# Prologue start-up: projection-weight staging slots, load order on the sync queue, and tensor-engine warm-up matmuls

A Trainium2 kernel in raw Bass, reviewed for correctness before it was run.

## The reference

~~~python
import math
import jax
import jax.numpy as jnp
from jax import lax
import numpy as np
D_MODEL = 1024
BATCH = 1
SEQ = 512
DEPTH = 1
DEC_BATCH = 8
DEC_SEQ = 4
PAST_LEN = 512
PAGE_SIZE = 128
ATTN_W = D_MODEL // 2
POOL_W = D_MODEL - ATTN_W
HEAD_DIM = 64
QK_HEAD = 2 * HEAD_DIM
VAL_DIM = 2 * HEAD_DIM
N_HEADS = ATTN_W // VAL_DIM
QK_W = N_HEADS * QK_HEAD
POOL_WINDOWS = (2, 4, 8, 16)
N_POOL_GROUPS = len(POOL_WINDOWS)
POOL_GROUP_W = POOL_W // N_POOL_GROUPS
POOL_BUF = max(POOL_WINDOWS) - 1
IN_W = POOL_W + 2 * QK_W + N_HEADS * VAL_DIM
MIX_W = POOL_W + N_HEADS * VAL_DIM
N_EXPERTS = 32
TOP_K = 4
D_FF = D_MODEL
SWIGLU_LIMIT = 7.0
SWIGLU_ALPHA = 1.702
EXPERT_BLOCK = 128
Q_BLOCK = 128
RMS_EPS = 1e-6
NEG_INF = -1e30
kernel_name = 'hymba_pool_diffattn_moe_step'
def _rmsnorm(x, g):
    xf = x.astype(jnp.float32)
    y = xf * lax.rsqrt(jnp.mean(xf * xf, axis=-1, keepdims=True) + RMS_EPS)
    return (y * g.astype(jnp.float32)).astype(x.dtype)
def _pool_mix(u_ext, pos0, n_out, pool_w, pool_scale):
    B, L, _ = u_ext.shape
    ug = u_ext.astype(jnp.float32).reshape(B, L, N_POOL_GROUPS, POOL_GROUP_W)
    cs = jnp.cumsum(ug, axis=1)
    pos = (pos0 + jnp.arange(L)).astype(jnp.float32)
    diffs = []
    for g, w in enumerate(POOL_WINDOWS):
        c = cs[:, :, g]
        c_prev = jnp.pad(c, ((0, 0), (w, 0), (0, 0)))[:, :L]
        cnt = jnp.minimum(float(w), pos + 1.0)
        diffs.append((c - c_prev) / cnt[None, :, None] - ug[:, :, g])
    d = jnp.stack(diffs, axis=2)[:, L - n_out:]
    out = jnp.einsum('btgc,gce->btge', d.astype(pool_w.dtype), pool_w)
    return (out.reshape(B, n_out, POOL_W) * pool_scale).astype(u_ext.dtype)
def _diff_attn_block(q, qpos, k, v, kpos, slopes, lam):
    s = jnp.einsum('bqhcd,bkhcd->bhcqk', q, k, preferred_element_type=jnp.float32) * (HEAD_DIM ** -0.5)
    dist = (qpos[:, None] - kpos[None, :]).astype(jnp.float32)
    s = s - slopes[None, :, None, None, None] * dist
    s = jnp.where(dist >= 0.0, s, NEG_INF)
    p = jax.nn.softmax(s, axis=-1)
    a = p[:, :, 0] - lam * p[:, :, 1]
    return jnp.einsum('bhqk,bkhe->bqhe', a.astype(v.dtype), v, preferred_element_type=jnp.float32)
def _diff_attention(q, k, v, qpos, kpos, slopes, lam):
    B, T = q.shape[0], q.shape[1]
    qb = Q_BLOCK if T % Q_BLOCK == 0 else T
    nb = T // qb
    qs = q.reshape(B, nb, qb, N_HEADS, 2, HEAD_DIM).swapaxes(0, 1)
    ps = qpos.reshape(nb, qb)
    out = lax.map(lambda a: _diff_attn_block(a[0], a[1], k, v, kpos, slopes, lam), (qs, ps))
    return out.swapaxes(0, 1).reshape(B, T, N_HEADS, VAL_DIM)
def _moe(h, router_w, router_b, w1, b1, w2, b2):
    N, D = h.shape
    logits = jnp.matmul(h, router_w, preferred_element_type=jnp.float32) + router_b.astype(jnp.float32)
    top_v, top_e = lax.top_k(logits, TOP_K)
    gates = jax.nn.softmax(top_v, axis=-1)
    A = N * TOP_K
    e_flat = top_e.reshape(A)
    g_flat = gates.reshape(A)
    tok_flat = jnp.arange(A, dtype=jnp.int32) // TOP_K
    order = jnp.argsort(e_flat)
    e_sorted = e_flat[order]
    counts = jnp.bincount(e_flat, length=N_EXPERTS)
    padded = (counts + EXPERT_BLOCK - 1) // EXPERT_BLOCK * EXPERT_BLOCK
    starts = jnp.cumsum(counts) - counts
    pad_ends = jnp.cumsum(padded)
    pad_starts = pad_ends - padded
    dest = pad_starts[e_sorted] + jnp.arange(A, dtype=jnp.int32) - starts[e_sorted]
    n_blocks = -(-A // EXPERT_BLOCK) + N_EXPERTS
    P = n_blocks * EXPERT_BLOCK
    row_tok = jnp.full((P,), N, jnp.int32).at[dest].set(tok_flat[order])
    row_gate = jnp.zeros((P,), jnp.float32).at[dest].set(g_flat[order])
    block_e = jnp.minimum(jnp.searchsorted(pad_ends, jnp.arange(n_blocks, dtype=jnp.int32) * EXPERT_BLOCK, side='right'), N_EXPERTS - 1)
    h_pad = jnp.concatenate([h, jnp.zeros((1, D), h.dtype)], axis=0)
    xb = h_pad[row_tok].reshape(n_blocks, EXPERT_BLOCK, D)
    def expert_block(args):
        xe, e = args
        a = xe @ w1[e] + b1[e]
        glu = jnp.minimum(a[:, 0::2], SWIGLU_LIMIT)
        lin = jnp.clip(a[:, 1::2], -SWIGLU_LIMIT, SWIGLU_LIMIT)
        act = glu * jax.nn.sigmoid(SWIGLU_ALPHA * glu) * (lin + 1.0)
        return act @ w2[e] + b2[e]
    yb = lax.map(expert_block, (xb, block_e)).reshape(P, D)
    y = jnp.zeros((N + 1, D), jnp.float32).at[row_tok].add(yb.astype(jnp.float32) * row_gate[:, None])
    return y[:N].astype(h.dtype)
def _layer(x, pos0, pool_prefix, k_prefix, v_prefix, lambda_init,
           norm1_g, w_in, pool_w, pool_scale, lq1, lk1, lq2, lk2, subln_g,
           w_out, norm2_g, router_w, router_b, w1, b1, w2, b2):
    B, T, D = x.shape
    xn = _rmsnorm(x, norm1_g)
    z = xn @ w_in
    u = z[..., :POOL_W]
    q = z[..., POOL_W:POOL_W + QK_W].reshape(B, T, N_HEADS, 2, HEAD_DIM)
    k_new = z[..., POOL_W + QK_W:POOL_W + 2 * QK_W].reshape(B, T, N_HEADS, QK_HEAD)
    v_new = z[..., POOL_W + 2 * QK_W:].reshape(B, T, N_HEADS, VAL_DIM)
    u_ext = u if pool_prefix is None else jnp.concatenate([pool_prefix.astype(u.dtype), u], axis=1)
    pool_pos0 = pos0 - (u_ext.shape[1] - T)
    pool_out = _pool_mix(u_ext, pool_pos0, T, pool_w, pool_scale)
    new_pool = u_ext[:, u_ext.shape[1] - POOL_BUF:]
    k_all = k_new if k_prefix is None else jnp.concatenate([k_prefix.astype(k_new.dtype), k_new], axis=1)
    v_all = v_new if v_prefix is None else jnp.concatenate([v_prefix.astype(v_new.dtype), v_new], axis=1)
    Lk = k_all.shape[1]
    qpos = pos0 + jnp.arange(T, dtype=jnp.int32)
    kpos = jnp.arange(Lk, dtype=jnp.int32)
    slopes = jnp.exp2(-8.0 * (jnp.arange(N_HEADS, dtype=jnp.float32) + 1.0) / N_HEADS)
    f32 = jnp.float32
    lam = (jnp.exp(jnp.sum(lq1.astype(f32) * lk1.astype(f32)))
           - jnp.exp(jnp.sum(lq2.astype(f32) * lk2.astype(f32))) + lambda_init)
    o = _diff_attention(q, k_all.reshape(B, Lk, N_HEADS, 2, HEAD_DIM), v_all, qpos, kpos, slopes, lam)
    o = (_rmsnorm(o, subln_g) * (1.0 - lambda_init)).astype(x.dtype).reshape(B, T, N_HEADS * VAL_DIM)
    mix = jnp.concatenate([pool_out, o], axis=-1) @ w_out
    h = x + mix
    ff = _moe(_rmsnorm(h, norm2_g).reshape(B * T, D), router_w, router_b, w1, b1, w2, b2)
    h = h + ff.reshape(B, T, D)
    return h, new_pool, k_new, v_new
def setup_inputs(seed: int = 0) -> dict:
    key = jax.random.key(seed)
    ks = jax.random.split(key, 26)
    f32 = jnp.float32
    n_pages = PAST_LEN // PAGE_SIZE
    n_used = DEC_BATCH * n_pages
    n_phys = n_used + max(1, n_used // 4)
    def nrm(k, shape, s):
        return jax.random.normal(k, shape, f32) * s
    page_table = jax.random.permutation(ks[5], n_phys)[:n_used].reshape(DEC_BATCH, n_pages).astype(jnp.int32)
    return {
        'x_prompt': nrm(ks[0], (BATCH, SEQ, D_MODEL), 1.0),
        'x_sample': nrm(ks[1], (DEC_BATCH, DEC_SEQ, D_MODEL), 1.0),
        'state_pool': nrm(ks[2], (DEPTH, DEC_BATCH, POOL_BUF, POOL_W), 1.0),
        'cache_k': nrm(ks[3], (DEPTH, n_phys, PAGE_SIZE, N_HEADS, QK_HEAD), 1.0),
        'cache_v': nrm(ks[4], (DEPTH, n_phys, PAGE_SIZE, N_HEADS, VAL_DIM), 1.0),
        'page_table': page_table,
        'norm1_g': 1.0 + nrm(ks[6], (DEPTH, D_MODEL), 0.02),
        'w_in': nrm(ks[7], (DEPTH, D_MODEL, IN_W), D_MODEL ** -0.5),
        'pool_w': nrm(ks[8], (DEPTH, N_POOL_GROUPS, POOL_GROUP_W, POOL_GROUP_W), POOL_GROUP_W ** -0.5),
        'pool_scale': 1.0 + nrm(ks[9], (DEPTH, POOL_W), 0.1),
        'lambda_q1': nrm(ks[10], (DEPTH, HEAD_DIM), 0.1),
        'lambda_k1': nrm(ks[11], (DEPTH, HEAD_DIM), 0.1),
        'lambda_q2': nrm(ks[12], (DEPTH, HEAD_DIM), 0.1),
        'lambda_k2': nrm(ks[13], (DEPTH, HEAD_DIM), 0.1),
        'subln_g': 1.0 + nrm(ks[14], (DEPTH, VAL_DIM), 0.02),
        'w_out': nrm(ks[15], (DEPTH, MIX_W, D_MODEL), MIX_W ** -0.5),
        'norm2_g': 1.0 + nrm(ks[16], (DEPTH, D_MODEL), 0.02),
        'router_w': nrm(ks[17], (DEPTH, D_MODEL, N_EXPERTS), D_MODEL ** -0.5),
        'router_b': nrm(ks[18], (DEPTH, N_EXPERTS), 0.01),
        'w1': nrm(ks[19], (DEPTH, N_EXPERTS, D_MODEL, 2 * D_FF), D_MODEL ** -0.5),
        'b1': nrm(ks[20], (DEPTH, N_EXPERTS, 2 * D_FF), 0.01),
        'w2': nrm(ks[21], (DEPTH, N_EXPERTS, D_FF, D_MODEL), D_FF ** -0.5),
        'b2': nrm(ks[22], (DEPTH, N_EXPERTS, D_MODEL), 0.01),
        'normf_g': 1.0 + nrm(ks[23], (D_MODEL,), 0.02),
    }
def reference(x_prompt, x_sample, state_pool, cache_k, cache_v, page_table,
              norm1_g, w_in, pool_w, pool_scale, lambda_q1, lambda_k1, lambda_q2, lambda_k2,
              subln_g, w_out, norm2_g, router_w, router_b, w1, b1, w2, b2, normf_g):
    dec_batch, n_pages = page_table.shape
    past_len = n_pages * cache_k.shape[2]
    hp = x_prompt
    hs = x_sample
    pool_p, pool_s, kp_l, vp_l, ks_l, vs_l = [], [], [], [], [], []
    for l in range(DEPTH):
        lambda_init = 0.8 - 0.6 * math.exp(-0.3 * l)
        params = (norm1_g[l], w_in[l], pool_w[l], pool_scale[l], lambda_q1[l], lambda_k1[l],
                  lambda_q2[l], lambda_k2[l], subln_g[l], w_out[l], norm2_g[l],
                  router_w[l], router_b[l], w1[l], b1[l], w2[l], b2[l])
        hp, pp, kp, vp = _layer(hp, 0, None, None, None, lambda_init, *params)
        k_past = cache_k[l][page_table].reshape(dec_batch, past_len, N_HEADS, QK_HEAD)
        v_past = cache_v[l][page_table].reshape(dec_batch, past_len, N_HEADS, VAL_DIM)
        hs, ps, kss, vss = _layer(hs, past_len, state_pool[l], k_past, v_past, lambda_init, *params)
        pool_p.append(pp)
        pool_s.append(ps)
        kp_l.append(kp)
        vp_l.append(vp)
        ks_l.append(kss)
        vs_l.append(vss)
    y_prompt = _rmsnorm(hp, normf_g)
    y_sample = _rmsnorm(hs, normf_g)
    return (y_prompt, y_sample, jnp.stack(pool_p), jnp.stack(pool_s), jnp.stack(kp_l), jnp.stack(vp_l), jnp.stack(ks_l), jnp.stack(vs_l))
_drawn_inputs = setup_inputs
def setup_inputs(seed=0):
    import zlib
    import numpy as np
    out = dict(_drawn_inputs(seed))
    spreads = {}
    factors = {'lambda_q1': 3.948, 'b1': 8.0, 'b2': 8.0, 'normf_g': 2.903}
    for name, (base, spread) in spreads.items():
        noise = np.random.default_rng([zlib.crc32(name.encode()), seed]).standard_normal(out[name].shape)
        drawn = base * np.exp(spread * noise) if base else spread * noise
        out[name] = jnp.asarray(drawn.astype(out[name].dtype))
    for name, factor in factors.items():
        out[name] = (out[name] * factor).astype(out[name].dtype)
    return out
~~~

## The kernel before

This version passed the check below.

Parts that the change does not touch are left out, as marked.

~~~python
import math
from contextlib import ExitStack
import numpy as np
import concourse.bass as bass
from concourse import mybir
ALU = mybir.AluOpType
ACT = mybir.ActivationFunctionType
F32 = mybir.dt.float32
F32R = mybir.dt.float32r
BF16 = mybir.dt.bfloat16
I32 = mybir.dt.int32
U32 = mybir.dt.uint32
AX = mybir.AxisListType.X
P = 128
D = 1024
SEQ = 512
NB = 8
NS = 4
NTOK = SEQ + NB * NS
TILES = [(0, 128), (128, 128), (256, 128), (384, 128), (512, 32)]
NT = len(TILES)
H = 4
HD = 64
PAST = 512
PAGES = 4
POOLW = 512
BUF = 15
P_STEP = 5 * 64 + 32
NE = 32
TOPK = 4
KT = D // P
EPS = 1e-6
LAMBDA_INIT = 0.2
LIMIT = 7.0
GATED_TOP = 7.0 / (1.0 + math.exp(-1.702 * 7.0))
WINDOWS = (2, 4, 8, 16)
SLOPES = [2.0 ** (-8.0 * (h + 1) / H) for h in range(H)]
MASKED = 1e34
RAW, RAW_OWN, RING = 12, 4, 4
CH = 2048
W1C, W2C = 8, 4
PER = W1C + W2C
PRO = 12
G, TT, TR = 4, 3, 32
CAP = TT * TR
QD = D // G
TW = TT * QD
FIRST = 2
A_V, A_QT, A_KT, A_DIST = 0, 2560, 4736, 6912
A_KN, A_BAND, A_US = 8000, 10560, 12352
A_XN, A_SQ1 = 8000, 9024
A_P, A_A, A_AT, A_ON, A_SQ = 8000, 10048, 11072, 12096, 12608
A_S, A_PT = 10240, 11328
A_H, A_XG, A_Y = 0, 5120, 5888
A_ACT, A_L, A_XT, A_SLOTS, A_Z1 = 6656, 7424, 8192, 8960, 10432
A_G2, A_H2T, A_SQ2, A_RW = 8192, 6144, 9216, 5120
A_RT, A_TRI, A_CUM = 5376, 5888, 10240
A_LAM, A_GSUB = 12864, 13120
ARENA = 13312
FINAL = (4, 0, 1, 2, 3)
OUT_UNITS = ([(0, c) for c in range(4)] + [(1, c) for c in range(4)] + [(3, 0), (3, 1)] + [(2, c) for c in range(4)]
             + [(3, 2), (3, 3)] + [(4, c) for c in range(4)])
W2_BIAS_BANK = (4, 0, 2, 4, 4)
SLOT_H = (0, 1, 3, 4, 2)
C_ID, C_IOTA = 0, 128
C_TOK = C_IOTA + 640
C_NEGM, C_M0, C_M1, C_SLOPE = C_TOK + 5, C_TOK + 6, C_TOK + 7, C_TOK + 8
C_EYE = C_TOK + 9
C_EPS = C_EYE + NE
C_SPARE = C_EPS + 1
C_ROW = C_SPARE + TT
C_G, C_G4, C_P2, C_P3 = C_ROW + 5, C_ROW + 6, C_ROW + 7, C_ROW + 8
NCONST = C_P3 + 1
# ... lines 74 to 128 left out
UNITS = units()
HI_AT = [min(i for i, u in enumerate(UNITS) if u[0] == c) + (2 if c < 7 else -1) for c in range(8)]
LAST_UNIT = [max(i for i, u in enumerate(UNITS) if u[0] == c) + 1 for c in range(8)]
def build(nc, a):
# ... lines 133 to 136 left out
    h2_dram = nc.dram_tensor("h2_rows", [NTOK, D], F32).ap()
    y_dram = nc.dram_tensor("sum_rows", [NTOK, D], F32).ap()
    slots_dram = nc.dram_tensor("slot_table", [TR * NE * TT, 2], F32).ap()
    h2_quarters = h2_dram.rearrange("r (q n) -> (r q) n", q=G)
    y_quarters = y_dram.rearrange("r (q n) -> (r q) n", q=G)
    with ExitStack() as ctx:
        def sb(name, shape, dt=F32):
            return ctx.enter_context(nc.sbuf_tensor(name, shape, dt))
        def sem(name):
            return ctx.enter_context(nc.semaphore(name))
        raw = sb("raw", [P, RAW_OWN, CH])
        halves = ExitStack()
        hi = halves.enter_context(nc.sbuf_tensor("hi", [P, RING, CH], F32R))
        lo = halves.enter_context(nc.sbuf_tensor("lo", [P, RING, CH], F32R))
# ... lines 151 to 184 left out
        ps = ctx.enter_context(nc.psum_tensor("ps", [P, 8, 512], F32))
# ... lines 186 to 224 left out
        def pair_at(q):
            if q == 0:
                return raw[:, 0:2, :]
            if q == RAW // 2 - 1:
                return raw[:, 2:4, :]
            at = (0, 4, 2, 6)[q - 1]
            return freed[:, at:at + 2, :]
        def raw_at(s):
            return pair_at(s // 2)[:, s % 2, :]
        g2, h2_t, rw = A(A_G2, D), A(A_H2T, 2, D), A(A_RW, KT, NE)
        h2 = raw[:, 2:4, :].rearrange("p s (a n) -> p (s a) n", a=2)
        sq1, sq2 = A(A_SQ1, D), A(A_SQ2, D)
        eps = cst[:, C_EPS:C_EPS + 1]
        def y_fin(t):
            return raw[:, t // 2, D * (t % 2):D * (t % 2) + D]
        B_NEW, B_SS, B_SV, B_OT = 4, 5, 6, 7
        def sample_cols(y, t):
            return y[:, 4:8, 512 + 16 * t:528 + 16 * t].rearrange("p h (b q) -> p h b q", q=NS)
        def every_32(src):
            return src.rearrange("p h (b x) -> p h b x", x=32)[:, :, :, 0:NS]
        x_t, first_t = A(A_XT, TW), act_t[:]
        gates_hi, gates_lo = t_hi[:, 0:NT, P:2 * P], t_lo[:, 0:NT, P:2 * P]
        neglam = st[:, 0:1]
        s_x = [sem(f"x_loaded{i}") for i in range(2)]
        s_cst = sem("constants_loaded")
        s_g1 = sem("g1_loaded")
        s_late = sem("pool_inputs_loaded")
        s_pro = {i: sem(f"projection_weights_loaded{i}") for i in (0, 2)}
        s_raw = [sem(f"raw_pair_loaded{i}") for i in range(RAW // 2)]
        s_hi, s_lo = sem("hi_done"), sem("lo_done")
        s_pad, s_ss, s_rt, s_xn, s_tp = sem("pads_zeroed"), sem("squares_summed"), sem("root_done"), sem("xn_done"), sem("xn_transposed")
        s_th, s_tl = sem("xt_hi_done"), sem("xt_lo_done")
        s_dve, s_act_c, s_pool_c = sem("dve_chain"), sem("act_chain"), sem("pool_chain")
        s_bh, s_lam, s_lame = sem("bias_rounded"), sem("lambda_dots"), sem("lambda_exps")
        s_bp, s_bd = sem("b1_part_rounded"), sem("b1_rest")
        s_z, s_ze = sem("z_unit_done"), sem("z_unit_out")
        s_kt, s_kte = sem("k_transposed"), sem("kt_out")
        s_d, s_de, s_po, s_ph, s_pl = sem("pool_diff"), sem("pool_diff_out"), sem("pool_lin"), sem("pool_hi"), sem("pool_lo")
        s_sc, s_sb, s_mx, s_e = sem("scores_done"), sem("scores_biased"), sem("max_done"), sem("exp_done")
        s_a, s_atr, s_ate, s_pv = sem("weights_done"), sem("weights_transposed"), sem("weights_t_out"), sem("pv_done")
# ... lines 265 to 297 left out
        s_carry = sem("carries_waits")
        block = ctx.enter_context(nc.Block())
        def first(m):
            return PRO + W1C + PER * (m - 1)
        def second(m):
            return PRO + W1C + PER * m + W1C
        EXTRA = PRO + PER * NE
        SCA = 16 * TT
        assert EXTRA % RAW == 0 and EXTRA % RING == 0 and PRO % RAW == 0
        def slot_count(g, off):
            return g * 2, off
        def pro_slot(g):
            return 2 if g >= 2 and g % 2 == 0 else 0
        def pro_loads(g):
            return sum(pro_slot(i) == pro_slot(g) for i in range(g + 1))
        class Chunks:
            def __init__(self, base, step):
                self.base, self.step = base, step
            def raw_slot(self, j):
                return (self.base + j) % RAW
            def slot(self, j):
                return (self.base + j) % RING
            def number(self, j):
                return self.step * PER + (self.base + j)
            def loaded(self, j):
                return self.step * (16 * PER // RAW) + 16 * ((self.base + j - PRO) // RAW + 1)
        def further_blocks(eng, body):
            most = eng.value_load(cnt[0:1, NE:NE + 1], min_val=0, max_val=NTOK)
# ... lines 326 to 332 left out
                            body(e, r, eng.snap(ran, min_val=0, max_val=NTOK * TOPK // CAP))
                            eng.reg_add(ran, ran, 1)
                        eng.nop()
        @block.sync
        def _(sp):
            def load_x(t):
                src, r = x_in[t]
                n = TILES[t][1]
                if t >= 2:
                    sp.wait_ge(s_xn, t - 1)
                sp.dma_start(x_buf[0:n, t % 2, :], src[r:r + n, :]).then_inc(s_x[t % 2], 16)
            def load_pro(g):
                if g == 1:
                    sp.wait_ge(s_lo, 1)
                if g == 2:
                    sp.wait_ge(s_tp, NT)
                if g >= 3:
                    sp.wait_ge(s_lo, g - 1)
                src = w_in[:, :, 256 * g:256 * g + 256] if g < 8 else w_out[:, :, 256 * (g - 8):256 * (g - 8) + 256]
                sp.dma_start(raw[:, pro_slot(g), :].rearrange("p (k n) -> p k n", k=KT), src).then_inc(s_pro[pro_slot(g)], 16)
            load_x(0)
            sp.dma_start(g1, a["norm1_g"].to_broadcast([P, D])).then_inc(s_g1, 16)
            load_x(1)
            sp.dma_start(cst[:], a["c_misc"]).then_inc(s_g1, 16)
            load_pro(0)
            load_x(2)
            load_x(3)
            load_pro(1)
            load_x(4)
            for third in range(3):
                copy = slice(NE * third, NE * third + NE)
                sp.dma_start(ar[copy, 0:2 * D], a["b1"][0]).then_inc(s_cst, 16)
                if third < 2:
                    sp.dma_start(ar[copy, 2 * D:3 * D], a["b2"][0]).then_inc(s_cst, 16)
            for i, n in enumerate(("lambda_q1", "lambda_k1", "lambda_q2", "lambda_k2")):
                sp.dma_start(lamv[:, i * HD:(i + 1) * HD], a[n].to_broadcast([P, HD])).then_inc(s_cst, 16)
            with nc.allow_non_contiguous_dma("640 words"):
                sp.dma_start(gsub, a["subln_g"].rearrange("a p -> p a")).then_inc(s_cst, 16)
                sp.dma_start(psc[:], a["pool_scale"][0].rearrange("(g p) -> p g", p=P)).then_inc(s_cst, 16)
            sp.dma_start(pt[:], a["page_table"].rearrange("b n -> (b n)").rearrange("(a n) -> a n", a=1)).then_inc(s_cst, 16)
            sp.dma_start(ar[:, A_DIST:A_DIST + 1088], a["c_dist"]).then_inc(s_cst, 16)
            sp.dma_start(ar[:, A_BAND:A_BAND + 1792], a["c_band"]).then_inc(s_cst, 16)
            load_pro(2)
            sp.wait_ge(s_xn, NT)
            sp.dma_start(state[0:NB * BUF, :], a["state_pool"][0].rearrange("b t n -> (b t) n")).then_inc(s_late, 16)
            sp.dma_start(pw, a["pool_w"][0].rearrange("g c e -> c g e")).then_inc(s_late, 16)
            for g in range(3, PRO):
                load_pro(g)
            sp.wait_ge(s_cst, 16 * 14)
            number = [sp.value_load(pt[0:1, i:i + 1], min_val=0, max_val=a["cache_k"].shape[1] - 1) for i in range(NB * PAGES)]
            def load_pages(cache, b, s):
                if s == 0:
                    sp.wait_ge(s_lo, PRO)
                if s == 1:
                    sp.wait_ge(s_po, 4)
                if s == 3:
                    sp.wait_ge(s_ust, 32)
                if s in (4, 8):
                    sp.wait_ge(s_kp, s)
# ... lines 392 to 401 left out
            def load_expert(ck, j, e, k, second_half):
                q = ck.raw_slot(j) // 2
                if second_half:
                    src = a["w2"][0][bass.ds(e, 1)].rearrange("a (p k) n -> (a p) k n", k=KT)[:, 2 * k:2 * k + 4, :]
                    dst = pair_at(q).rearrange("p s (k n) -> p (s k) n", k=2)
                else:
                    src = a["w1"][0][bass.ds(e, 1)].rearrange("a (p k) n -> (a p) k n", k=KT)[:, k:k + 2, :]
                    dst = pair_at(q)
                return sp.dma_start(dst, src).then_inc(s_raw[q], 16)
            start = Chunks(PRO, 0)
            for j in range(0, W1C, 2):
                if j == 0:
                    sp.wait_ge(s_vd, 2)
                if j >= 2:
                    sp.wait_ge(s_w, len(OUT_UNITS) - (2 if j < 6 else 0))
                load_expert(start, j, 0, j, False)
            def body_loads(n):
# ... lines 419 to 434 left out
            for j in range(0, W2C, 2):
                sp.wait_ge(s_pc, tail.number(j) - PRO - RAW + 2)
                load_expert(tail, j, NE - 1, j, True)
            sp.wait_ge(s_tab, 3)
            def further(e, r, i):
# ... lines 440 to 447 left out
            sp.wait_ge(s_gat, SCA * NE)
            sp.dma_start(raw[:, 3, 0:D], a["normf_g"].rearrange("(a n) -> a n", a=1).to_broadcast([P, D])).then_inc(s_gf, 16)
            sp.wait_ge(s_sca, SCA * NE)
            for t in FINAL:
                r, n = TILES[t]
                sp.dma_start(h_res[0:n, SLOT_H[t], :], y_dram[r:r + n, :]).then_inc(s_fy[t], 16)
            y_out = [(a["y_prompt"].rearrange("b t d -> (b t) d"), 128 * t) for t in range(4)] + [(a["y_sample"].rearrange("b t d -> (b t) d"), 0)]
            for p, t in enumerate(FINAL):
                n = TILES[t][1]
                sp.wait_ge(s_fd, p + 1)
                dst, o = y_out[t]
                sp.dma_start(dst[o:o + n, :], y_fin(t)[0:n, :]).then_inc(s_out, 16)
            sp.wait_ge(s_out, 16 * NT)
            sp.wait_ge(s_outp, 16 * 5)
        @block.gpsimd
        def _(pool):
            pool.memset(t_hi[:, :, NTOK:640].bitcast(F32), 0.0)
            pool.memset(t_lo[:, :, NTOK:640].bitcast(F32), 0.0)
            pool.memset(gate[:], 0.0)
            pool.memset(topf[:], 0.0)
            pool.memset(bias_r[:].bitcast(F32), 0.0)
            pool.memset(b1_parts[:], 0.0)
            pool.memset(rank[:], -1.0)
            pool.memset(vals[:], 0.0).then_inc(s_pad, 1)
            pool.wait_ge(s_cst, 16 * 14)
            lin_bias = ar[0:3 * NE, 0:2 * D].rearrange("p (n two) -> p two n", two=2)[:, 1, :]
            pool.tensor_scalar(lin_bias, lin_bias, 1.0, None, ALU.add).then_inc(s_b1, 1)
            pool.wait_ge(s_bh, 2)
            pool.memset(v_nat[:, 4, :], 0.0).then_inc(s_vz, 1)
            pool.wait_ge(s_xn, NT)
            pool.wait_ge(s_pad, 1)
            pool.wait_ge(s_ze, LAST_UNIT[1])
            pool.dma_start(a["new_pool_prompt"][0, 0], u_nat[P - BUF:P, 3, :]).then_inc(s_ust, 16)
            pool.dma_start(a["new_pool_sample"][0, :, BUF - NS:BUF, :], u_smp[0:32, :]).then_inc(s_ust, 16)
# ... lines 482 to 497 left out
            def reload_x(t, signal):
                src, r = x_in[t]
                n = TILES[t][1]
                pool.dma_start(h_res[0:n, SLOT_H[t], :], src[r:r + n, :]).then_inc(signal, 16)
            reload_x(0, s_xr[0])
            reload_x(1, s_xr[0])
# ... lines 504 to 513 left out
            for t, (r, n) in enumerate(TILES):
                pool.wait_ge(s_h2, t + 1)
                pool.dma_start(h2_dram[r:r + n, :], h2[0:n, t % 4, :]).then_inc(s_h2d if t else s_h2a, 16)
            pool.wait_ge(s_lge, NT)
            pool.wait_ge(s_tab, 3)
# ... lines 519 to 596 left out
                pool.wait_ge(s_ixe, i + (FIRST + 1))
                gather(i + NE, idx[:, FIRST], i + NE)
                scatter(i + NE, idx[:, FIRST])
                pool.wait_ge(s_sca, i * SCA + SCA * (NE + 1))
                pool.sem_inc(s_carry, 1)
            further_blocks(pool, further)
        @block.scalar
        def _(act_e):
            def gate_exp(t):
                n = TILES[t][1]
                act_e.wait_ge(s_gm, t + 1)
                act_e.activation(gate[0:n, t, :], top[0:n, 0:4], ACT.Exp, bias=st[0:n, 44:45], accum_out=st[0:n, 45:46]).then_inc(s_ge, 1)
            def split_hi(slot_raw, slot, loaded):
                act_e.wait_ge(s_pro[slot_raw], loaded)
                act_e.activation(hi[:, slot, :], raw[:, slot_raw, :], ACT.Copy).then_inc(s_hi, 1)
            def pro_hi(g):
                if g >= RING:
                    act_e.wait_ge(s_z, LAST_UNIT[g - RING])
                split_hi(pro_slot(g), g % RING, 16 * pro_loads(g))
            def norm1_sums(t):
                n = TILES[t][1]
                act_e.wait_ge(s_x[t % 2], 16 * (t // 2 + 1))
                act_e.activation(sq1[0:n, :], x_buf[0:n, t % 2, :], ACT.Square, accum_out=st[0:n, 2 + t:3 + t]).then_inc(s_ss, 1)
                act_e.wait_ge(s_ss, t + 1)
                act_e.activation(st[0:n, 8 + t:9 + t], st[0:n, 2 + t:3 + t], ACT.Sqrt, scale=1.0 / D, bias=eps[0:n]).then_inc(s_rt, 1)
            act_e.wait_ge(s_g1, 32)
            norm1_sums(0)
            for t, (_, n) in enumerate(TILES):
                if t + 1 < NT:
                    norm1_sums(t + 1)
                if t == 0:
                    pro_hi(0)
                act_e.wait_ge(s_tp, t + 1)
                if t == 0:
                    act_e.wait_ge(s_pad, 1)
                src = ps[:, 2 * (t % 2):2 * (t % 2) + 2, :].rearrange("p b (k c) -> p (b k) c", c=P)[:, :, 0:n]
                act_e.activation(t_hi[:, :, P * t:P * t + n], src, ACT.Copy).then_inc(s_th, 1)
                if t == 3:
                    pro_hi(1)
            def b1_part(n):
                if n == 0:
                    act_e.wait_ge(s_b1, 1)
                else:
                    act_e.wait_ge(s_bd, n)
                act_e.activation(b1_parts[0:3 * NE], ar[0:3 * NE, 0:2 * D], ACT.Copy).then_inc(s_bp, 1)
            def biases():
                act_e.wait_ge(s_b1, 1)
                act_e.activation(bias_r[0:2 * NE], ar[0:2 * NE, 2 * D:3 * D], ACT.Copy).then_inc(s_bh, 1)
                b1_part(0)
            def lambda_exps():
# ... lines 647 to 649 left out
            for i, (c, kind, t, part) in enumerate(UNITS):
                if i in HI_AT:
                    pro_hi(HI_AT.index(i) + 2)
                if i == NT + 1:
                    biases()
# ... lines 655 to 662 left out
                if kind == "q":
                    h = 2 * (c - 2) + t
                    n = NTOK // 2
                    act_e.activation(q_t[:, h, n * part:n * part + n], ps[:, bank, 0:n], ACT.Copy, scale=HD ** -0.5).then_inc(s_ze, 1)
                else:
                    n = TILES[t][1]
# ... lines 669 to 672 left out
                    dst = u_smp[0:n, col:col + 256] if kind == "u" and t == 4 else dst[0:n, t, col:col + 256]
                    act_e.activation(dst, ps[0:n, bank, 0:256], ACT.Copy).then_inc(s_ze, 1)
                if i + 1 in LAST_UNIT[6:]:
                    pro_hi(LAST_UNIT.index(i + 1) + RING)
            def pool_diff(g):
# ... lines 678 to 680 left out
                if g == 1:
                    act_e.wait_ge(s_lo, PRO - 1)
                act_e.activation(d_t[g % 2][:, 0:512], ps[:, 2 * (g % 2), :], ACT.Copy)
                act_e.activation(d_t[g % 2][:, 512:544], ps[:, 2 * (g % 2) + 1, 0:32], ACT.Copy).then_inc(s_de, 1)
            def pool_hi(g):
                act_e.wait_ge(s_po, g + 1)
                b = 4 + 2 * (g % 2)
                act_e.activation(t_hi[:, g, 0:512], ps[:, b, :], ACT.Copy, scale=psc[:, g:g + 1])
                act_e.activation(t_hi[:, g, 512:544], ps[:, b + 1, 0:32], ACT.Copy, scale=psc[:, g:g + 1]).then_inc(s_ph, 1)
            act_e.wait_ge(s_late, 32)
            for g in range(4):
# ... lines 692 to 720 left out
            def o_hi(i):
                act_e.wait_ge(s_ot, i + 1)
                src = ps[:, 6 + i % 2, :].rearrange("p (h c) -> p h c", c=P)
                if i < 4:
                    act_e.activation(t_hi[:, 4:8, P * i:P * i + P], src, ACT.Copy, scale=gsub).then_inc(s_oh_, 1)
                else:
                    act_e.activation(sample_cols(t_hi, i - 4), every_32(src), ACT.Copy, scale=gsub).then_inc(s_oh_, 1)
            def weights_t(i):
                nk = P * (i // 4 + 1)
                act_e.wait_ge(s_atr, i + 1)
                if i >= 2:
                    act_e.wait_ge(s_pv, i - 1)
                act_e.activation(at_sb[:, i % 2, 0:nk], ps[:, 4 + i % 2, 0:nk], ACT.Copy).then_inc(s_ate, 1)
            for i in range(17):
                if i < 16:
# ... lines 736 to 756 left out
            def page_t(g):
# ... lines 758 to 762 left out
                for b in range(2):
                    act_e.activation(kt_s[g % 2][:, b, :], ps[:, b, :], ACT.Copy).then_inc(s_kc, 1)
            page_t(0)
            o_square(3)
# ... lines 767 to 784 left out
            def h2_out(t):
# ... lines 786 to 789 left out
                src = ps[:, 0:2, :].rearrange("p b (k c) -> p (b k) c", c=P)[:, :, 0:n]
                act_e.activation(h2_t[:, t % 2, :].rearrange("p (k c) -> p k c", c=P)[:, :, 0:n], src, ACT.Copy).then_inc(s_h2e, 1)
            norm2_sums(0)
            norm2_sums(1)
# ... lines 794 to 816 left out
            def selector(e, w1_done):
                if w1_done is not None:
                    act_e.wait_ge(s_pc, w1_done)
                act_e.activation(sel_w1[:], cst[:, bass.ds(C_EYE + e, 1)].to_broadcast([P, TR]), ACT.Copy).then_inc(s_bs, 1)
            def bias_rows(m):
                act_e.wait_ge(s_bm, m + 1)
                if not isinstance(m, int) or m > 0:
                    act_e.wait_ge(s_z1, m * 2)
                act_e.activation(bias_t, ps[:, 7, :], ACT.Copy).then_inc(s_bt, 1)
            def gated(m, half, w1_done):
                lo_i, hi_i = ((0, 1), (1, 3))[half]
# ... lines 828 to 830 left out
                if half == 0 and (not isinstance(m, int) or m > 0):
                    act_e.wait_ge(s_ae, m)
                act_e.activation(dst, src[:, 0], ACT.Gelu_apprx_sigmoid).then_inc(s_s, 1)
            def y_out(m, done, gates):
                act_e.wait_ge(s_pc, done)
                if not isinstance(m, int) or m > 0:
                    act_e.wait_ge(s_sca, m * SCA)
                act_e.activation(slot_g[:], gates, ACT.Copy).then_inc(s_act_c, 1)
                act_e.wait_ge(s_act_c, m + 1)
                for i in range(TT):
# ... lines 841 to 847 left out
            act_e.activation(gates_hi[0:2 * NE, 0:4, :], gates_t[0], ACT.Copy)
            act_e.activation(gates_hi[0:2 * NE, 4, 0:TILES[4][1]], gates_t[1], ACT.Copy).then_inc(s_gth, 1)
            act_e.wait_ge(s_bp, 3)
            selector(0, None)
# ... lines 852 to 884 left out
            for p, t in enumerate(FINAL):
                n = TILES[t][1]
                act_e.wait_ge(s_fy[t], 16)
                act_e.activation(raw[0:n, 3, D:2 * D], h_res[0:n, SLOT_H[t], :], ACT.Square, accum_out=st[0:n, 50 + t:51 + t]).then_inc(s_fr, 1)
                act_e.wait_ge(s_fr, 2 * p + 1)
                act_e.activation(st[0:n, 50 + t:51 + t], st[0:n, 50 + t:51 + t], ACT.Sqrt, scale=1.0 / D, bias=eps[0:n]).then_inc(s_fr, 1)
        @block.vector
        def _(v):
            chain = [0]
            def link(ins):
                chain[0] += 1
                ins.then_inc(s_dve, 1)
                v.wait_ge(s_dve, chain[0])
            def split_lo(slot_raw, slot, hi_done):
                v.wait_ge(s_hi, hi_done)
                v.tensor_tensor(lo[:, slot, :], raw[:, slot_raw, :], hi[:, slot, :].bitcast(F32), ALU.subtract).then_inc(s_lo, 1)
            def pro_lo(g):
                split_lo(pro_slot(g), g % RING, g + 1)
            def norm1_rows(t):
                n = TILES[t][1]
                v.wait_ge(s_rt, t + 1)
                link(v.reciprocal(st[0:n, 2 + t:3 + t], st[0:n, 8 + t:9 + t]))
                if t >= 2:
                    v.wait_ge(s_tp, t - 1)
                v.scalar_tensor_tensor(out=xn[t % 2][0:n, :], in0=x_buf[0:n, t % 2, :], scalar=st[0:n, 2 + t:3 + t], in1=g1[0:n, :],
                                       op0=ALU.mult, op1=ALU.mult).then_inc(s_xn, 1)
            v.wait_ge(s_g1, 32)
            norm1_rows(0)
            for t, (_, n) in enumerate(TILES):
                if t + 1 < NT:
# ... lines 915 to 917 left out
                v.wait_ge(s_th, t + 1)
                src = ps[:, 2 * (t % 2):2 * (t % 2) + 2, :].rearrange("p b (k c) -> p (b k) c", c=P)[:, :, 0:n]
                v.tensor_tensor(t_lo[:, :, P * t:P * t + n], src, t_hi[:, :, P * t:P * t + n].bitcast(F32), ALU.subtract).then_inc(s_tl, 1)
                if t == 3:
                    pro_lo(1)
# ... lines 923 to 925 left out
            v.wait_ge(s_bh, 1)
            v.scalar_tensor_tensor(out=bias_r[0:2 * NE], in0=bias_r[0:2 * NE].bitcast(F32), scalar=cst[0:2 * NE, C_NEGM:C_NEGM + 1],
                                   in1=ar[0:2 * NE, 2 * D:3 * D], op0=ALU.mult, op1=ALU.add).then_inc(s_bh, 1)
            def b1_rest(n):
# ... lines 930 to 959 left out
            for g in range(4):
# ... lines 961 to 964 left out
                v.scalar_tensor_tensor(out=t_lo[:, g, 512:544], in0=ps[:, b + 1, 0:32], scalar=psc[:, g:g + 1],
                                       in1=t_hi[:, g, 512:544].bitcast(F32), op0=ALU.mult, op1=ALU.subtract).then_inc(s_pl, 1)
            def o_squares(i):
                v.wait_ge(s_o2, i - 3)
# ... lines 969 to 978 left out
            def o_lo(i):
                v.wait_ge(s_oh_, i + 1)
                src = ps[:, 6 + i % 2, :].rearrange("p (h c) -> p h c", c=P)
                if i < 4:
                    v.scalar_tensor_tensor(out=t_lo[:, 4:8, P * i:P * i + P], in0=src, scalar=gsub, in1=t_hi[:, 4:8, P * i:P * i + P].bitcast(F32),
                                           op0=ALU.mult, op1=ALU.subtract).then_inc(s_ol, 1)
                else:
                    v.scalar_tensor_tensor(out=sample_cols(t_lo, i - 4), in0=every_32(src), scalar=gsub, in1=sample_cols(t_hi, i - 4).bitcast(F32),
                                           op0=ALU.mult, op1=ALU.subtract).then_inc(s_ol, 1)
            def bias_max(i):
                qt, h = i // 4, i % 4
# ... lines 990 to 996 left out
                v.wait_ge(s_sb, i + 1)
                v.tensor_reduce(st[:, 20 + p2:22 + p2], pr[:, p2:p2 + 2, 0:nk], AX, ALU.max, negate=True).then_inc(s_mx, 1)
            def weights(i):
                nk = P * (i // 4 + 1)
# ... lines 1001 to 1044 left out
            def sample_softmax(t):
# ... lines 1046 to 1048 left out
                link(v.scalar_tensor_tensor(out=s_smp[:, t, 512:544], in0=dist_s[:, 512 + 32 * t:544 + 32 * t], scalar=cst[:, C_SLOPE:C_SLOPE + 1],
                                            in1=ps[:, B_NEW, 32 * t:32 * t + 32], op0=ALU.mult, op1=ALU.add))
                v.tensor_reduce(st[:, 32 + t:33 + t], s_smp[:, t, :], AX, ALU.max, negate=True).then_inc(s_smx, 1)
                v.wait_ge(s_se, t + 1)
                link(v.reciprocal(st[:, 34 + t:35 + t], st[:, 34 + t:35 + t]))
# ... lines 1054 to 1067 left out
            def residual(t, chunks=range(4)):
                n = TILES[t][1]
                v.wait_ge(s_xr[t // 2], 16 if t == 4 else 32)
                for c in chunks:
                    i = OUT_UNITS.index((t, c))
# ... lines 1073 to 1151 left out
            def indices(m, column, link_at):
# ... lines 1153 to 1158 left out
                v.scalar_tensor_tensor(out=idx[:, column, :], in0=got[:, :, 0], scalar=cst[:, C_G4:C_G4 + 1], in1=unused[:],
                                       op0=ALU.add, op1=ALU.add).then_inc(s_ixe, 1)
            def blocks_turned(dst, src):
                return v.transpose(dst.rearrange("p (i c t) -> p i c t", i=TT, t=TR), src.rearrange("p i (f c) -> p i c f", c=KT))
            def x_rows(m, w1_done, dst):
# ... lines 1164 to 1172 left out
            def clamp(m, half, w1_done):
# ... lines 1174 to 1176 left out
                v.wait_ge(s_z1, m * 2 + (half + 1))
                v.tensor_scalar(dst, src[:, 1], 1.0 + LIMIT, 1.0 - LIMIT, ALU.min, ALU.max).then_inc(s_l, 1)
            def gate_lin(m, half):
                cols = (slice(0, QD), slice(QD, TW))[half]
# ... lines 1181 to 1235 left out
            v.tensor_tensor(gates_lo[0:2 * NE, 0:4, :], gates_t[0], gates_hi[0:2 * NE, 0:4, :].bitcast(F32), ALU.subtract)
            v.tensor_tensor(gates_lo[0:2 * NE, 4, 0:TILES[4][1]], gates_t[1], gates_hi[0:2 * NE, 4, 0:TILES[4][1]].bitcast(F32), ALU.subtract).then_inc(s_gtl, 1)
            make_onehot(1)
            w2_bias(0)
# ... lines 1240 to 1254 left out
            v.wait_ge(s_tl2, 16 * G)
            v.tensor_scalar(idx_t.rearrange("p e i -> p (e i)"), table.rearrange("p e i b -> p b (e i)")[:, 0, :], cst[:, C_G:C_G + 1], None, ALU.add).then_inc(s_tix, 1)
            body(0)
            with v.Fori(1, NE - 2) as n:
# ... lines 1259 to 1269 left out
                v.sem_inc(s_carry, 1)
            further_blocks(v, further)
            v.wait_ge(s_gf, 16)
            for p, t in enumerate(FINAL):
                n = TILES[t][1]
                v.wait_ge(s_fr, 2 * p + 2)
                v.reciprocal(st[0:n, 50 + t:51 + t], st[0:n, 50 + t:51 + t]).then_inc(s_fc, 1)
                v.wait_ge(s_fc, p + 1)
                v.scalar_tensor_tensor(out=y_fin(t)[0:n, :], in0=h_res[0:n, SLOT_H[t], :], scalar=st[0:n, 50 + t:51 + t],
                                       in1=raw[0:n, 3, 0:D], op0=ALU.mult, op1=ALU.mult).then_inc(s_fd, 1)
        @block.tensor
        def _(pe):
            pe.wait_ge(s_g1, 32)
            def x_transposed(t):
                n = TILES[t][1]
                pe.wait_ge(s_xn, t + 1)
                if t >= 2:
                    pe.wait_ge(s_tl, t - 1)
                for k in range(KT):
                    last = pe.transpose(ps[:, 2 * (t % 2) + k // 4, P * (k % 4):P * (k % 4) + n], xn[t % 2][0:n, P * k:P * k + P], ident[0:n, 0:n])
                last.then_inc(s_tp, 1)
            def three(out, lhs, rhs, start, stop):
                for q, (l, r) in enumerate(((lhs[0], rhs[0]), (lhs[0], rhs[1]), (lhs[1], rhs[0]))):
                    last = pe.matmul(out, l, r, start=start and q == 0, stop=stop and q == 2)
                return last
            def k_transposes(hp):
                pe.wait_ge(s_ze, LAST_UNIT[4 + hp])
                if hp:
                    pe.wait_ge(s_kte, 1)
                for hh in range(2):
                    cols = slice(P * (2 * hp + hh), P * (2 * hp + hh) + P)
                    for t in range(4):
                        pe.transpose(ps[:, 2 * hh, P * t:P * t + P], k_nat[:, t, cols], ident)
                    last = pe.transpose(ps[:, 2 * hh + 1, 0:32], k_nat[0:32, 4, cols], ident[0:32, 0:32])
                last.then_inc(s_kt, 1)
            wv = [[r[:, s, :].rearrange("p (k n) -> p k n", k=KT) for s in range(RING)] for r in (hi, lo)]
            x_transposed(0)
            x_transposed(1)
            for i, (c, kind, t, part) in enumerate(UNITS):
                pe.wait_ge(s_lo, c + 1)
                if i < NT:
                    pe.wait_ge(s_tl, i + 1)
                if i >= 4:
                    pe.wait_ge(s_ze, i - 3)
                bank = 4 + i % 4
                w = [wv[0][c % RING], wv[1][c % RING]]
                for k in range(KT):
                    if kind == "q":
                        n = NTOK // 2
                        last = three(ps[:, bank, 0:n], [y[:, k, P * t:P * t + P] for y in w],
                                     [y[:, k, n * part:n * part + n] for y in (t_hi, t_lo)], k == 0, k == KT - 1)
                    else:
                        last = three(ps[:, bank, 0:256], [y[:, k, P * t:P * t + P] for y in (t_hi, t_lo)],
                                     [y[:, k, :] for y in w], k == 0, k == KT - 1)
                last.then_inc(s_z, 1)
                if i + 2 < NT:
# ... lines 1326 to 1330 left out
            def diff(g):
# ... lines 1332 to 1340 left out
                pe.matmul(ps[:, b + 1, 0:32], state[0:NB * BUF, ch], sband[0:NB * BUF, g, 0, :], start=True, stop=False)
                pe.matmul(ps[:, b + 1, 0:32], u_smp[0:32, ch], sband[0:32, g, 1, :], start=False, stop=True).then_inc(s_d, 1)
            def linear(g):
                pe.wait_ge(s_de, g + 1)
# ... lines 1345 to 1347 left out
                pe.matmul(ps[:, b, :], pw[:, g, :], d_t[g % 2][:, 0:512], start=True, stop=True)
                pe.matmul(ps[:, b + 1, 0:32], pw[:, g, :], d_t[g % 2][:, 512:544], start=True, stop=True).then_inc(s_po, 1)
            pe.wait_ge(s_late, 32)
            pe.wait_ge(s_kte, 2)
# ... lines 1352 to 1394 left out
            def page_transposes(g):
# ... lines 1396 to 1398 left out
                for b in range(4):
                    if h == 0:
                        pe.wait_ge(s_pg[b], 64 * (t + 1))
                    if g >= 1:
                        pe.wait_ge(s_kc if b < 2 else s_kd, 2 * g - 1 + b % 2)
                    if g == 4 and b == 2:
                        pe.wait_ge(s_he, 4)
# ... lines 1406 to 1452 left out
            def out_product(t, chunks=range(4)):
                pe.wait_ge(s_ol, t + 1 if t < 4 else 6)
                for c in chunks:
                    i = OUT_UNITS.index((t, c))
                    if t == 0:
                        pe.wait_ge(s_lo, 8 + c + 1)
                    if i < 2 or 4 <= i < 6:
                        pe.wait_ge(s_kd, 8 + 8 * (i // 4))
# ... lines 1461 to 1535 left out
            def w1(ck, j, m, selected, rows_ready, x_of=x_t):
# ... lines 1537 to 1540 left out
                if j % 2 == 0:
                    pe.wait_ge(s_raw[ck.raw_slot(j) // 2], ck.loaded(j))
                w = raw_at(ck.raw_slot(j))
                for i in range(TT):
# ... lines 1545 to 1557 left out
            def w2(ck, j, m, act_of=act_t):
# ... lines 1559 to 1563 left out
                if j % 2 == 0:
                    pe.wait_ge(s_raw[ck.raw_slot(j) // 2], ck.loaded(j))
                w = raw_at(ck.raw_slot(j))
                for half in range(2):
# ... lines 1568 to 1618 left out
_OUTS = [
# ... lines 1620 to 1624 left out
def program(nc, shapes):
    aps = {n: nc.dram_tensor(n, s, mybir.dt.from_np(t), kind="ExternalInput").ap() for n, (s, t) in shapes.items()}
    for n, s in _OUTS:
        aps[n] = nc.dram_tensor("out_" + n, s, F32, kind="ExternalOutput").ap()
# ... lines 1629 to 1639 left out
~~~

## The change

The change brings the first three projection-weight chunks in at the start, so that the first matmuls do not wait for a single staging slot to be emptied. Chunks 1 and 2 are staged in the `hi` and `lo` ring slots that chunk 3 will fill later, viewed through `freed`, and each staging slot gets its own load semaphore. The tensor engine also runs zero matmuls on the early-zeroed `b1_parts` into bank 7, so that its clock is already raised when the real work arrives.

~~~diff
--- before.py
+++ after.py
@@ -248,9 +248,10 @@
         s_x = [sem(f"x_loaded{i}") for i in range(2)]
         s_cst = sem("constants_loaded")
         s_g1 = sem("g1_loaded")
         s_late = sem("pool_inputs_loaded")
-        s_pro = {i: sem(f"projection_weights_loaded{i}") for i in (0, 2)}
+        s_pro = [sem(f"projection_weights_loaded{i}") for i in range(4)]
+        s_warm = sem("filler_zeroed")
         s_raw = [sem(f"raw_pair_loaded{i}") for i in range(RAW // 2)]
         s_hi, s_lo = sem("hi_done"), sem("lo_done")
         s_pad, s_ss, s_rt, s_xn, s_tp = sem("pads_zeroed"), sem("squares_summed"), sem("root_done"), sem("xn_done"), sem("xn_transposed")
         s_th, s_tl = sem("xt_hi_done"), sem("xt_lo_done")
@@ -306,9 +307,11 @@
         assert EXTRA % RAW == 0 and EXTRA % RING == 0 and PRO % RAW == 0
         def slot_count(g, off):
             return g * 2, off
         def pro_slot(g):
-            return 2 if g >= 2 and g % 2 == 0 else 0
+            return {0: 0, 1: 1, 2: 3}.get(g, 2 if g % 2 == 0 else 0)
+        def pro_raw(g):
+            return {0: raw[:, 0, :], 1: freed[:, RING - 1, :], 2: raw[:, 2, :], 3: freed[:, 2 * RING - 1, :]}[pro_slot(g)]
         def pro_loads(g):
             return sum(pro_slot(i) == pro_slot(g) for i in range(g + 1))
         class Chunks:
             def __init__(self, base, step):
@@ -341,24 +344,25 @@
                 if t >= 2:
                     sp.wait_ge(s_xn, t - 1)
                 sp.dma_start(x_buf[0:n, t % 2, :], src[r:r + n, :]).then_inc(s_x[t % 2], 16)
             def load_pro(g):
-                if g == 1:
+                if g == 3:
                     sp.wait_ge(s_lo, 1)
-                if g == 2:
+                if g == 4:
                     sp.wait_ge(s_tp, NT)
-                if g >= 3:
+                if g >= 5:
                     sp.wait_ge(s_lo, g - 1)
                 src = w_in[:, :, 256 * g:256 * g + 256] if g < 8 else w_out[:, :, 256 * (g - 8):256 * (g - 8) + 256]
-                sp.dma_start(raw[:, pro_slot(g), :].rearrange("p (k n) -> p k n", k=KT), src).then_inc(s_pro[pro_slot(g)], 16)
+                sp.dma_start(pro_raw(g).rearrange("p (k n) -> p k n", k=KT), src).then_inc(s_pro[pro_slot(g)], 16)
             load_x(0)
+            load_pro(0)
             sp.dma_start(g1, a["norm1_g"].to_broadcast([P, D])).then_inc(s_g1, 16)
+            sp.dma_start(cst[:], a["c_misc"]).then_inc(s_g1, 16)
             load_x(1)
-            sp.dma_start(cst[:], a["c_misc"]).then_inc(s_g1, 16)
-            load_pro(0)
+            load_pro(1)
+            load_pro(2)
             load_x(2)
             load_x(3)
-            load_pro(1)
             load_x(4)
             for third in range(3):
                 copy = slice(NE * third, NE * third + NE)
                 sp.dma_start(ar[copy, 0:2 * D], a["b1"][0]).then_inc(s_cst, 16)
@@ -371,13 +375,13 @@
                 sp.dma_start(psc[:], a["pool_scale"][0].rearrange("(g p) -> p g", p=P)).then_inc(s_cst, 16)
             sp.dma_start(pt[:], a["page_table"].rearrange("b n -> (b n)").rearrange("(a n) -> a n", a=1)).then_inc(s_cst, 16)
             sp.dma_start(ar[:, A_DIST:A_DIST + 1088], a["c_dist"]).then_inc(s_cst, 16)
             sp.dma_start(ar[:, A_BAND:A_BAND + 1792], a["c_band"]).then_inc(s_cst, 16)
-            load_pro(2)
+            load_pro(3)
             sp.wait_ge(s_xn, NT)
             sp.dma_start(state[0:NB * BUF, :], a["state_pool"][0].rearrange("b t n -> (b t) n")).then_inc(s_late, 16)
             sp.dma_start(pw, a["pool_w"][0].rearrange("g c e -> c g e")).then_inc(s_late, 16)
-            for g in range(3, PRO):
+            for g in range(4, PRO):
                 load_pro(g)
             sp.wait_ge(s_cst, 16 * 14)
             number = [sp.value_load(pt[0:1, i:i + 1], min_val=0, max_val=a["cache_k"].shape[1] - 1) for i in range(NB * PAGES)]
             def load_pages(cache, b, s):
@@ -460,14 +464,14 @@
             sp.wait_ge(s_out, 16 * NT)
             sp.wait_ge(s_outp, 16 * 5)
         @block.gpsimd
         def _(pool):
+            pool.memset(b1_parts[:], 0.0).then_inc(s_warm, 1)
             pool.memset(t_hi[:, :, NTOK:640].bitcast(F32), 0.0)
             pool.memset(t_lo[:, :, NTOK:640].bitcast(F32), 0.0)
             pool.memset(gate[:], 0.0)
             pool.memset(topf[:], 0.0)
             pool.memset(bias_r[:].bitcast(F32), 0.0)
-            pool.memset(b1_parts[:], 0.0)
             pool.memset(rank[:], -1.0)
             pool.memset(vals[:], 0.0).then_inc(s_pad, 1)
             pool.wait_ge(s_cst, 16 * 14)
             lin_bias = ar[0:3 * NE, 0:2 * D].rearrange("p (n two) -> p two n", two=2)[:, 1, :]
@@ -605,28 +609,27 @@
             def gate_exp(t):
                 n = TILES[t][1]
                 act_e.wait_ge(s_gm, t + 1)
                 act_e.activation(gate[0:n, t, :], top[0:n, 0:4], ACT.Exp, bias=st[0:n, 44:45], accum_out=st[0:n, 45:46]).then_inc(s_ge, 1)
-            def split_hi(slot_raw, slot, loaded):
-                act_e.wait_ge(s_pro[slot_raw], loaded)
-                act_e.activation(hi[:, slot, :], raw[:, slot_raw, :], ACT.Copy).then_inc(s_hi, 1)
             def pro_hi(g):
                 if g >= RING:
                     act_e.wait_ge(s_z, LAST_UNIT[g - RING])
-                split_hi(pro_slot(g), g % RING, 16 * pro_loads(g))
+                if g == RING - 1:
+                    act_e.wait_ge(s_lo, 2)
+                act_e.wait_ge(s_pro[pro_slot(g)], 16 * pro_loads(g))
+                act_e.activation(hi[:, g % RING, :], pro_raw(g), ACT.Copy).then_inc(s_hi, 1)
             def norm1_sums(t):
                 n = TILES[t][1]
                 act_e.wait_ge(s_x[t % 2], 16 * (t // 2 + 1))
                 act_e.activation(sq1[0:n, :], x_buf[0:n, t % 2, :], ACT.Square, accum_out=st[0:n, 2 + t:3 + t]).then_inc(s_ss, 1)
                 act_e.wait_ge(s_ss, t + 1)
                 act_e.activation(st[0:n, 8 + t:9 + t], st[0:n, 2 + t:3 + t], ACT.Sqrt, scale=1.0 / D, bias=eps[0:n]).then_inc(s_rt, 1)
             act_e.wait_ge(s_g1, 32)
             norm1_sums(0)
+            pro_hi(0)
             for t, (_, n) in enumerate(TILES):
                 if t + 1 < NT:
                     norm1_sums(t + 1)
-                if t == 0:
-                    pro_hi(0)
                 act_e.wait_ge(s_tp, t + 1)
                 if t == 0:
                     act_e.wait_ge(s_pad, 1)
                 src = ps[:, 2 * (t % 2):2 * (t % 2) + 2, :].rearrange("p b (k c) -> p (b k) c", c=P)[:, :, 0:n]
@@ -894,13 +897,11 @@
             def link(ins):
                 chain[0] += 1
                 ins.then_inc(s_dve, 1)
                 v.wait_ge(s_dve, chain[0])
-            def split_lo(slot_raw, slot, hi_done):
-                v.wait_ge(s_hi, hi_done)
-                v.tensor_tensor(lo[:, slot, :], raw[:, slot_raw, :], hi[:, slot, :].bitcast(F32), ALU.subtract).then_inc(s_lo, 1)
             def pro_lo(g):
-                split_lo(pro_slot(g), g % RING, g + 1)
+                v.wait_ge(s_hi, g + 1)
+                v.tensor_tensor(lo[:, g % RING, :], pro_raw(g), hi[:, g % RING, :].bitcast(F32), ALU.subtract).then_inc(s_lo, 1)
             def norm1_rows(t):
                 n = TILES[t][1]
                 v.wait_ge(s_rt, t + 1)
                 link(v.reciprocal(st[0:n, 2 + t:3 + t], st[0:n, 8 + t:9 + t]))
@@ -1278,8 +1279,13 @@
                 v.scalar_tensor_tensor(out=y_fin(t)[0:n, :], in0=h_res[0:n, SLOT_H[t], :], scalar=st[0:n, 50 + t:51 + t],
                                        in1=raw[0:n, 3, 0:D], op0=ALU.mult, op1=ALU.mult).then_inc(s_fd, 1)
         @block.tensor
         def _(pe):
+            def keep_warm(bank, times):
+                for _ in range(times):
+                    pe.matmul(ps[:, bank, :], b1_parts[:, 0:P], b1_parts[:, 0:512], start=True, stop=True)
+            pe.wait_ge(s_warm, 1)
+            keep_warm(7, 34)
             pe.wait_ge(s_g1, 32)
             def x_transposed(t):
                 n = TILES[t][1]
                 pe.wait_ge(s_xn, t + 1)
@@ -1304,8 +1310,9 @@
                 last.then_inc(s_kt, 1)
             wv = [[r[:, s, :].rearrange("p (k n) -> p k n", k=KT) for s in range(RING)] for r in (hi, lo)]
             x_transposed(0)
             x_transposed(1)
+            keep_warm(7, 8)
             for i, (c, kind, t, part) in enumerate(UNITS):
                 pe.wait_ge(s_lo, c + 1)
                 if i < NT:
                     pe.wait_ge(s_tl, i + 1)
~~~

## The check

The check is the build for the chip, then a run in the instruction-level simulator with its race detector on. The run must end, and the outputs must be finite and agree with the reference within bounds. The ways it can end:

A. it passes
B. a data race: two accesses to the same memory (SBUF, PSUM or DRAM) that nothing orders, a PSUM bank conflict among them
C. a semaphore race: a wait that different increments can meet, or an increment or clear that is not ordered with a wait and can change what the wait sees
D. deadlock or hang: instructions wait on each other for ever, whether the build finds the cycle, the simulator stops, or the run times out
E. NaN or inf turns up in an output or on the way
F. wrong values: finite, but they differ from the reference by more than the check allows
G. a read of memory that was never written or still holds another tile's data, or an access out of bounds
H. the build refuses the kernel: no space, an operand or instruction that the hardware rules do not allow, or a check of the builder such as low-precision accumulation
I. the chip stops the program with an error

## The review, before the run

**Aliasing of the new staging slots (highest risk).** `pro_raw` puts chunk 1 in `freed[:, RING - 1, :]` and chunk 2 in `freed[:, 2 * RING - 1, :]`. The order `(0, 4, 2, 6)` in `pair_at`, read with the `s_w` waits of the first expert loads, fits `freed[0..3]` = `hi[0..3]` and `freed[4..7]` = `lo[0..3]`. Chunk 1 therefore sits in `hi[3]` and chunk 2 in `lo[3]`.
- `hi[3]` is first overwritten by `pro_hi(3)`, which now has `act_e.wait_ge(s_lo, 2)`. `pro_lo(1)` has then finished reading, and it had waited for `s_hi` 2, so `pro_hi(1)` is done as well.
- `lo[3]` is first overwritten by `pro_lo(3)`. It waits for `s_hi` 4, so `pro_hi(2)` has read chunk 2. The other reader, `pro_lo(2)`, is an earlier instruction on the same in-order Vector engine.
- That last pair is write-after-read in program order, with no semaphore of its own. The hazard that the Trainium skill's VectorE page measures is read-after-write, which the kernel covers with `link`. This pair should stand.

**Load counts.** Slots for g = 0..11 are 0, 1, 3, 0, 2, 0, 2, 0, 2, 0, 2, 0.
- `pro_loads` gives 1, 1, 1, 2, 1, 3, 2, 4, 3, 5, 4, 6, which matches the increments on each `s_pro`.
- Chunk 3 reuses slot 0 after `s_lo` 1. Chunk 5 waits for `s_lo` 4, so `pro_lo(3)` is done. Chunk 6 waits for `s_lo` 5, so `pro_lo(4)` is done, and the pattern continues.
- No two loads on one `s_pro` semaphore are in flight together.
- Chunk 4 is the first in raw slot 2 and keeps the `s_tp` NT wait that chunk 2 had.
- Slot 2 is last used by chunk 10, so `act_e.wait_ge(s_lo, PRO - 1)` in `pool_diff` still fits.

**Sync queue order.** Previously `load_pro(2)` made `state` and `pw` follow `s_tp` NT. Now they follow only `load_pro(3)` and `sp.wait_ge(s_xn, NT)`.
- This is safe if they overlay `x_buf` or `g1`, and a race if they overlay `xn`, whose last reader is the PE transpose.
- Their layout is not shown. The arena has no room: `k_nat` spans 8000 to 10560 and the band follows.
- The page load with s = 1 waits for `s_po` 4, which points to raw slot 1. Slot 2's own `s_tp` wait points to `xn` there, and `A_XN` puts another part in the arena.
- The explicit `s_xn` wait also suits `x_buf` or `g1`. Its readers are finished by then: Vector through `s_xn`, ScalarE through `s_rt`.
- The constant loads no longer stand behind the `s_lo` 1 wait on the sync queue. Their arena ranges (0–3072, 6912–8000, 10560–12352, 12864 up) miss `A_XN` and `A_SQ1`.

**Deadlock.** Loads 0, 1 and 2 have no waits. `pro_hi(0)` itself waits only for load 0. `load_pro(3)` needs `pro_lo(0)`. `s_tp` NT needs the chunk 0 units and the x loads, all queued earlier. `pro_hi(3)` needs `pro_lo(1)`, which comes in the t == 3 trip. No cycle was found.

**Warm-up matmuls.**
- `b1_parts` is fully zeroed before `s_warm`, so there is no NaN read.
- ScalarE overwrites it in `b1_part(0)` at unit index 6. By then ScalarE has waited for `s_tp` NT, and the third tile's transposes follow the last `keep_warm` on the PE.
- Each write covers 512 fp32 columns, exactly bank 7. Transposes use banks 0–3, and unit 3 is bank 7's first real user, on the same engine with `start` on its first matmul. No other engine touches bank 7 before that unit's evacuation.
- Both operands share a dtype, and zeros reach no output.

**Other.** `pro_raw(g)` is [128, 2048], and its rearrange with k = 8 is legal. Three more semaphores should fit. Arithmetic is unchanged.

The place that deserves the least trust is the `state` and `pw` loads that lost the `s_tp` ordering, then the `pro_lo(2)` to `pro_lo(3)` pair.

A 0.79, B 0.12, C 0.02, D 0.02, E 0.01, F 0.01, G 0.01, H 0.02, I 0.00

Forecast: A

## The result

The version failed with a data race.

~~~text
RaceCondition: Single-core race (core 0)
WRITE(lo) without proper synchronization with prior op READ(freed) which is DVE instruction #18, but this WRITE is only synchronized with DVE instructions through #17.
Prior Instruction I-1927 : DVE TensorTensor wait:S[hi_done]>=3 out=[dt.float32r@lo_set+4096:[[8192, 128], [1, 2048]]] in=[dt.float32@freed_set+14336:[[16384, 128], [1, 2048]], dt.float32@hi_set+4096:[[8192, 128], [1, 2048]]] op=AluOpType.subtract  update:S[lo_done]++1
Current Instruction I-1929 : DVE TensorTensor wait:S[hi_done]>=4 out=[dt.float32r@lo_set+6144:[[8192, 128], [1, 2048]]] in=[dt.float32@raw_set:[[8192, 128], [1, 2048]], dt.float32@hi_set+6144:[[8192, 128], [1, 2048]]] op=AluOpType.subtract  update:S[lo_done]++1
~~~

## The repair

A later version passed the same check. Against the failing version:

~~~diff
--- before.py
+++ after.py
@@ -894,18 +894,20 @@
         @block.vector
         def _(v):
             chain = [0]
             def link(ins):
                 chain[0] += 1
                 ins.then_inc(s_dve, 1)
                 v.wait_ge(s_dve, chain[0])
             def pro_lo(g):
                 v.wait_ge(s_hi, g + 1)
+                if g == RING - 1:
+                    v.wait_ge(s_lo, RING - 1)
                 v.tensor_tensor(lo[:, g % RING, :], pro_raw(g), hi[:, g % RING, :].bitcast(F32), ALU.subtract).then_inc(s_lo, 1)
             def norm1_rows(t):
                 n = TILES[t][1]
                 v.wait_ge(s_rt, t + 1)
                 link(v.reciprocal(st[0:n, 2 + t:3 + t], st[0:n, 8 + t:9 + t]))
                 if t >= 2:
                     v.wait_ge(s_tp, t - 1)
                 v.scalar_tensor_tensor(out=xn[t % 2][0:n, :], in0=x_buf[0:n, t % 2, :], scalar=st[0:n, 2 + t:3 + t], in1=g1[0:n, :],
                                        op0=ALU.mult, op1=ALU.mult).then_inc(s_xn, 1)
~~~

## Why

The fault is the staging place of chunk 2 together with the wait in `pro_lo`. `pro_raw(2)` returns `freed[:, 2 * RING - 1, :]`, which is slot 7, at element 7 × 2048 = 14336 of the partition. The `lo` ring lies in the second half of `freed`, so `lo[3]` starts at 4 × 2048 + 3 × 2048 = 14336. These are the same bytes.

The operands identify the two instructions in the message.
- I-1927 waits for `hi_done` 3, reads `freed_set+14336` and writes `lo_set+4096`, which is slot 2. It is `pro_lo(2)`.
- I-1929 waits for `hi_done` 4, reads `raw_set` at slot 0 and writes `lo_set+6144`, which is slot 3. It is `pro_lo(3)`.

So `pro_lo(3)` writes over the input of `pro_lo(2)`. Both run on the Vector engine, and the only wait that `pro_lo` itself puts before the second is `v.wait_ge(s_hi, g + 1)`.

What does `s_hi` 4 prove? It comes from `pro_hi(3)`, which waits for `s_lo` 2 and for the second load on `s_pro[0]`. That load was issued after `s_lo` 1. `s_lo` 2 proves that `pro_lo(0)` and `pro_lo(1)` are done and says nothing of `pro_lo(2)`.

The tensor engine adds nothing about `pro_lo(2)`. `HI_AT[1]` places `pro_hi(3)` two units after chunk 1 begins, and the units of chunks 0 and 1 wait for no more than 1 and 2 on `s_lo`. An order over `pro_lo(2)` would need a wait that proves it complete, such as `s_lo` 3, made or passed on before the overwrite.

The detector follows semaphores, and it did not accept program order on one engine for this pair. It found the write synchronised with DVE instructions through #17, while the read was #18.

In the version before, chunk 2 was staged in `raw[:, 2, :]`, outside the ring. There `pro_lo(3)` overwrote no input of an earlier `pro_lo`.

The repair adds two lines:
- `if g == RING - 1:`
- `v.wait_ge(s_lo, RING - 1)`

`s_lo` reaches 3 only when `pro_lo(0)`, `pro_lo(1)` and `pro_lo(2)` have all completed. `pro_lo(3)` therefore starts after the read is over. This is a real ordering through the reader's completion semaphore, so it cures the pair and does not merely silence the check. It adds no cycle, because `pro_lo(2)` comes earlier on the same engine.

The condition covers the only affected trip. `pro_raw` names `lo[3]` for chunk 2 alone, and g = 3 is the first `pro_lo` that writes that slot. For chunk 1 in `hi[3]`, the failing version already had `act_e.wait_ge(s_lo, 2)` before the overwrite.

Nothing else differs between the failing and the passing version. The new load order, the earlier `state` and `pw` loads, the four `s_pro` semaphores and `keep_warm` all passed as they stand and play no part in the failure.

The evidence does not settle whether values would ever have been wrong. The run stopped at the detector, and no outputs of the failing version are shown. Staging chunk 2 outside the `lo` ring would also avoid the overlap.

## On a chip

Nothing shown proves harm on a chip. The Trainium skill's VectorE page measures stale data only for a read that follows a write on the same engine without a semaphore, and this pair is a write that follows a read. If the write did overtake, the `lo` part of chunk 2 would be computed from wrong staging data, but the run shows only the checker's objection.

## The review in hindsight

The review found the exact pair and then excused it: "That last pair is write-after-read in program order, with no semaphore of its own. The hazard that the Trainium skill's VectorE page measures is read-after-write, which the kernel covers with `link`. This pair should stand." It assumed that the race detector takes order on one engine as ordering, and that a hazard which a page does not measure is no hazard for the check.

The code allowed a stricter test: list what `s_hi` 4 carries. `pro_hi(3)` waits for `s_lo` 2, one short of the 3 that would cover `pro_lo(2)`. The review named both `s_hi` 4 and `s_lo` 2, used `s_lo` 2 correctly for `hi[3]`, and for `lo[3]` relied on program order instead.

It gave first place for least trust to the `state` and `pw` loads, which the passing version leaves untouched, and put this pair second. Its B at 0.12 was too low for a pair it had itself described as having no semaphore.

## What to carry to other kernels

When a change stages data in a buffer that a later step of the same pipeline will fill, list every reader of the staged bytes and find the semaphore value that proves each one complete before the overwrite. Do this for a reader on the writing engine as well: for this pair the race detector did not count program order on the Vector engine as synchronisation. Trace what the existing wait really carries, in numbers, since here `hi_done` 4 implied `lo_done` 2 and the overwrite needed 3.
